# A change to a kernel

A Trainium2 kernel in Tile. Each change is traced through the code before it is run; then its result is given, and at the end why.

## The inputs

From the reference program:

~~~python
D_MODEL = 1024
BATCH = 1
SEQ = 512
DEPTH = 2
GRID_W = 64
CTX_LEN = 256
HEAD_DIM = 64
ROPE_BASE = 10000.0
NEG_INF = -1e30
EPS = 1e-6
POOL_WINDOWS = (2, 4, 8, 16)
POOL_GROUPS = 4
POOL_GROUP_DIM = 64
POOL_W = POOL_GROUPS * POOL_GROUP_DIM
NA_HEADS = 4
NA_ROWS = 8
NA_COLS = 16
NA_W = NA_HEADS * HEAD_DIM
SWA_HEADS = 4
SWA_KV_HEADS = 2
SWA_WINDOW = 128
SWA_BLOCK = 128
MLA_HEADS = 4
MLA_Q_RANK = 256
MLA_KV_RANK = 128
MLA_NOPE = 64
MLA_ROPE = 32
MLA_V = 64
MLA_Q_BLOCK = 128
MLA_SCALE = (MLA_NOPE + MLA_ROPE) ** -0.5
N_BRANCH = 4
BRANCH_W = 256
FFN_HIDDEN = -(-8 * D_MODEL // (3 * 256)) * 256
OFF_NA_K = 0
OFF_NA_V = OFF_NA_K + NA_W
OFF_SWA_K = OFF_NA_V + NA_W
OFF_SWA_V = OFF_SWA_K + SWA_KV_HEADS * HEAD_DIM
OFF_MLA_CKV = OFF_SWA_V + SWA_KV_HEADS * HEAD_DIM
OFF_MLA_KR = OFF_MLA_CKV + MLA_KV_RANK
KV_COLS = OFF_MLA_KR + MLA_ROPE
OFF_NA_Q = KV_COLS
OFF_SWA_Q = OFF_NA_Q + NA_W
OFF_MLA_CQ = OFF_SWA_Q + SWA_HEADS * HEAD_DIM
F32 = jnp.float32
def setup_inputs(seed: int = 0) -> dict:
    key = jax.random.key(seed)
    ks = jax.random.split(key, 24)
    D = D_MODEL
    L = DEPTH
    def nrm(k, shape, s):
        return jax.random.normal(k, shape, F32) * s
    return {
        "x": nrm(ks[0], (BATCH, SEQ, D), 1.0),
        "c": nrm(ks[1], (BATCH, D), 1.0),
        "ctx": nrm(ks[2], (BATCH, CTX_LEN, D), 1.0),
        "c_ctx": nrm(ks[3], (D,), 1.0),
        "ada_w": nrm(ks[4], (L, D, 6 * D), D ** -0.5),
        "ada_b": nrm(ks[5], (L, 6 * D), 0.01),
        "norm1_g": 1.0 + nrm(ks[6], (L, D), 0.1),
        "norm2_g": 1.0 + nrm(ks[7], (L, D), 0.1),
        "w_in": nrm(ks[8], (L, D, IN_COLS), D ** -0.5),
        "pool_w": nrm(ks[9], (L, POOL_GROUPS, POOL_GROUP_DIM, POOL_GROUP_DIM), POOL_GROUP_DIM ** -0.5),
        "pool_scale": 1.0 + nrm(ks[10], (L, POOL_W), 0.1),
        "na_rpb": nrm(ks[11], (L, NA_HEADS, 2 * NA_ROWS - 1, 2 * NA_COLS - 1), 0.1),
        "swa_sink": nrm(ks[12], (L, SWA_HEADS), 0.5),
        "mla_q_norm": 1.0 + nrm(ks[13], (L, MLA_Q_RANK), 0.1),
        "mla_kv_norm": 1.0 + nrm(ks[14], (L, MLA_KV_RANK), 0.1),
        "mla_w_uq": nrm(ks[15], (L, MLA_Q_RANK, MLA_HEADS * (MLA_NOPE + MLA_ROPE)), MLA_Q_RANK ** -0.5),
        "mla_w_uk": nrm(ks[16], (L, MLA_KV_RANK, MLA_HEADS, MLA_NOPE), MLA_KV_RANK ** -0.5),
        "mla_w_uv": nrm(ks[17], (L, MLA_KV_RANK, MLA_HEADS, MLA_V), MLA_KV_RANK ** -0.5),
        "w_branch": nrm(ks[18], (L, N_BRANCH, BRANCH_W, D), BRANCH_W ** -0.5),
        "w_out": nrm(ks[19], (L, D, D), D ** -0.5),
        "ffn_w1": nrm(ks[20], (L, D, FFN_HIDDEN), D ** -0.5),
        "ffn_w3": nrm(ks[21], (L, D, FFN_HIDDEN), D ** -0.5),
        "ffn_w2": nrm(ks[22], (L, FFN_HIDDEN, D), FFN_HIDDEN ** -0.5),
        "final_norm_g": 1.0 + nrm(ks[23], (D,), 0.1),
    }
def setup_inputs(seed=0):
    import zlib
    import numpy as np
    out = dict(_drawn_inputs(seed))
    spreads = {}
    factors = {'ada_b': 2.736, 'na_rpb': 8.0, 'swa_sink': 8.0, 'mla_q_norm': 8.0, 'mla_kv_norm': 3.281}
    for name, (base, spread) in spreads.items():
        noise = np.random.default_rng([zlib.crc32(name.encode()), seed]).standard_normal(out[name].shape)
        drawn = base * np.exp(spread * noise) if base else spread * noise
        out[name] = jnp.asarray(drawn.astype(out[name].dtype))
    for name, factor in factors.items():
        out[name] = (out[name] * factor).astype(out[name].dtype)
    return out
~~~

## The kernel

This version passes the check below. Parts that the changes do not touch are left out, as marked.

~~~python
from collections import deque
from contextlib import ExitStack, nullcontext
import numpy as np
import concourse.bass as bass
import concourse.tile as tile
from concourse import mybir
from concourse.masks import make_identity
from concourse._compat import with_exitstack
F32 = mybir.dt.float32
F32R = mybir.dt.float32r
I32 = mybir.dt.int32
AF = mybir.ActivationFunctionType
# ... lines 13 to 16 left out
D = 1024
NX = 512
NC_ = 256
NT = NX + NC_
KD = D // 128
# ... lines 22 to 32 left out
class Stream:
    def __init__(self):
        self.jobs, self.gen, self.job, self.late = deque(), None, None, []
    def add(self, run, load=None):
# ... lines 37 to 42 left out
    def defer(self, us, fn, key=None):
        self.late.append([us, fn, key])
    def need(self, *keys):
        while any(e[2] in keys for e in self.late):
            e = next(e for e in self.late if e[2] in keys)
            self.late.remove(e)
            e[1]()
    def flush(self):
        while self.late:
            self.late.pop(0)[1]()
    def step(self):
        if self.gen is None:
# ... lines 55 to 62 left out
        if us is None:
            self.job["done"], self.gen = True, None
            return 0.0
        for e in list(self.late):
            e[0] -= us
            if e[0] <= 0 and e in self.late:
                self.late.remove(e)
                e[1]()
        return us
    def until(self, job, late=True):
        while not job["done"]:
            self.step()
        if late:
            self.flush()
    def drain(self):
        while self.step() is not None:
            pass
        self.flush()
    def drive(self, gen):
        credit = 0.0
        for want in gen:
            credit += want
            while credit > 0:
                us = self.step()
                if us is None:
                    break
                credit -= us
@with_exitstack
def kernel_body(ctx: ExitStack, tc: tile.TileContext, a: dict, out: bass.AP):
    nc = tc.nc
    cp = ctx.enter_context(tc.tile_pool(name="cp", bufs=1))
    hp = ctx.enter_context(tc.tile_pool(name="hp", bufs=1))
    xp = ctx.enter_context(tc.tile_pool(name="xp", bufs=1))
    wp = ctx.enter_context(tc.tile_pool(name="wp", bufs=1))
    rp = ctx.enter_context(tc.tile_pool(name="rp", bufs=1))
    tp = ctx.enter_context(tc.tile_pool(name="tp", bufs=1))
    pp = ctx.enter_context(tc.tile_pool(name="pp", bufs=1, space=PSUM))
# ... lines 100 to 103 left out
        return rp.tile(shape, dtype, tag=tag, name=name, bufs=RBUFS[tag])
    def tmp(shape, dtype, name):
        return tp.tile(shape, dtype, tag="t", name=name, bufs=7)
    def psum(tag, name, n=512):
        return pp.tile([128, 512], F32, tag=tag, name=name, bufs={"mm": 3, "sc": 2, "tr": 2, "pv": 1}[tag])[:, :n]
    def act_copy(o, i, scale=1.0):
        nc.scalar.activation(out=o, in_=i, func=AF.Copy, scale=scale)
    def sub_hi(o, i, hi):
        nc.vector.tensor_tensor(out=o, in0=i, in1=hi.bitcast(F32), op=ALU.subtract)
    def mm3(ps, ah, al, bh, bl, start, stop):
        nc.tensor.matmul(ps, ah, bh, start=start, stop=False)
        nc.tensor.matmul(ps, ah, bl, start=False, stop=False)
        return nc.tensor.matmul(ps, al, bh, start=False, stop=stop).ins
    def split_w(raw, shape, name, tiles=None):
        hi, lo = tiles or (wp.tile(shape, F32R, tag="w" + t, name=name + t, bufs=4) for t in ("hi", "lo"))
        act_copy(hi, raw)
        cur["lo"].tensor_tensor(out=lo, in0=raw, in1=hi.bitcast(F32), op=ALU.subtract)
        return hi, lo
    def load_w(src, shape, name, tiles=None):
        raw = wp.tile(shape, F32, tag="wraw", name=name + "r", bufs=3)
        nc.sync.dma_start(raw, src)
        return split_w(raw, shape, name, tiles)
    def slab(w, c0, name, r0=0, kn=KD, keep=None):
        out = []
        for k in range(0, kn, 4):
            n = min(4, kn - k)
            src = w[r0 + 128 * k:r0 + 128 * (k + n), c0:c0 + 128].rearrange("(k p) c -> p k c", p=128)
            tiles = [big(keep, [128, n, 128], F32R, name + t) for t in ("hi", "lo")] if keep else None
            out.append((*load_w(src, [128, n, 128], name, tiles), k, n))
        return out
    def block(src, shape, name):
# ... lines 135 to 141 stand in the diff
        for hi, lo, k0, n in w:
            for j in range(n):
                hh, hl = h[k0 + j]
                cur["pe"] = mm3(ps, hi[:, j, :], lo[:, j, :], hh[:, s0:s1], hl[:, s0:s1], k0 + j == 0, k0 + j == kn - 1)
                if (j + 1) % step and j < n - 1:
                    continue
# ... lines 148 to 154 stand in the diff
            yield sum(us)
    def feat_job(w, c0, name, pieces, post):
        def run(ws):
            for p in pieces:
                ps = psum("mm", "ps_" + name, p[1] - p[0])
                yield from mm_piece(ps, ws, cur["h"], p)
                post(ps, p)
        return st.add(run, lambda: slab(w, c0, name))
    ident = cp.tile([128, 128], F32, name="ident")
    make_identity(nc, ident)
    ones = cp.tile([128, 128], F32, name="ones")
    nc.vector.memset(ones, 1.0)
    quads = cp.tile([128, 128], F32, name="quads")
    nc.vector.tensor_reduce(out=quads[:, 0:32], in_=ident.rearrange("p (q i) -> p i q", q=4), axis=AX.X, op=ALU.add)
    for q in range(1, 4):
        nc.vector.tensor_copy(quads[:, 32 * q:32 * q + 32], quads[:, 0:32])
    swm = cp.tile([128, 384], F32, name="swm")
    pedge = cp.tile([128, 2, 17], F32, name="pedge")
    sinkb = cp.tile([128, 2, 4], F32, name="sinkb")
    cols = cp.tile([128, 128], F32, name="cols")
    cols2 = cp.tile([128, 10], F32, name="cols2")
    mods = [cp.tile([128, 48, 2], F32, name=f"mod{l}") for l in range(2)]
    csp = cp.tile([128, KD, 4], F32R, name="csp")
    cs32 = cp.tile([128, KD, 2], F32, name="cs32")
    def c_ada(l, b):
        return cols[:, 48 * l + b:48 * l + b + 4]
    def c_norm(which, l, m):
        c0 = 96 + 16 * which + 8 * l + m
        return cols[:, c0:c0 + 4]
    def c_pool(l, i):
        return cols2[:, 2 * l + i:2 * l + i + 1]
# ... lines 186 to 190 left out
    def load_c():
        cr = tmp([8, 2, 128], F32, "cr")
# ... lines 193 to 195 left out
    def load_rows(parts):
        rows = tmp([128, 128], F32, "rows")
        n = 0
        for src in parts:
# ... lines 200 to 202 left out
    def turn_rows(rows, n, dst):
        ps = psum("sc", "ps_rows", n)
        nc.tensor.transpose(ps, rows[:n, :], ident[:n, :n])
        nc.vector.tensor_copy(dst, ps)
    def silu_c(cr):
        ct = tmp([8, 2, 128], F32, "ct")
# ... lines 209 to 211 left out
        ps = psum("sc", "ps_c", 16)
        for j in range(2):
            nc.tensor.transpose(ps[:, 8 * j:8 * j + 8], ct[:, j, :], ident[:8, :8])
        src = ps.rearrange("p (j k) -> p k j", j=2)
        nc.vector.tensor_copy(cs32, src)
        act_copy(csp[:, :, 0:2], src)
        sub_hi(csp[:, :, 2:4], src, csp[:, :, 0:2])
    def ada_cols(l, b0, src, nj):
# ... lines 220 to 228 left out
        kind, m = divmod(b0, KD)
        if kind in (1, 4):
            nc.vector.scalar_tensor_tensor(out=v, in0=v, scalar=1.0, in1=wide(c_norm(kind // 4, l, m)), op0=ALU.add, op1=ALU.mult)
        elif kind in (2, 5):
# ... lines 233 to 236 left out
    def ada_start():
        groups = (0, 8, 4, 12)
        steps = [(b0, k) for b0 in groups for k in range(KD)]
        w = {}
        def prepare(i):
# ... lines 242 to 247 left out
            w[i] = [rp.tile([128, 512], F32R, tag=t, name="ada" + t, bufs=3) for t in ("ph", "pl")]
            if i % 4 == 3:
                nc.vector.tensor_copy(w[i][0], raw)
            else:
                act_copy(w[i][0], raw)
            nc.vector.tensor_tensor(out=w[i][1], in0=raw, in1=w[i][0].bitcast(F32), op=ALU.subtract)
# ... lines 254 to 256 left out
        for i, (b0, k) in enumerate(steps):
            prepare(i + 4)
            if k == 0:
                ps = psum("tr", "ps_ada")
            wi = w.pop(i)
            n = 2 if i < 16 else 4
            if n == 2:
                nc.tensor.matmul(ps[0:2, :], cs32[:, k, :], wi, start=(k == 0), stop=(k == KD - 1))
            else:
                nc.tensor.matmul(ps[0:4, :], csp[:, k, :], wi[0], start=(k == 0), stop=False)
                nc.tensor.matmul(ps[0:4, :], csp[:, k, :], wi[1], start=False, stop=(k == KD - 1))
            yield
            if k == KD - 1:
                row = tmp([n, 512], F32, "adar")
                act_copy(row, ps[0:n, :])
                yield
                ps2 = psum("tr", "ps_adat", 4 * n)
# ... lines 274 to 283 left out
    def ada_rest():
        groups = [(0, b) for b in range(16, 48, 4)] + [(1, b) for b in range(0, 48, 4)]
        raws, loaded = {}, 0
        def load(n):
            nonlocal loaded
            while loaded < min(n, KD * len(groups)):
                (l, b0), k = groups[loaded // KD], loaded % KD
# ... lines 291 to 293 left out
        def finish(l, b0, nj, part):
            ps = psum("pv", "ps_ada", 32)
# ... lines 296 to 298 left out
            cur["groups"] += 1
        load(3)
        yield
        for i in range(KD * len(groups)):
            (l, b0), k = groups[i // KD], i % KD
# ... lines 304 to 306 left out
            if k == 0:
                acc = [psum("sc", "adaacc") for _ in range(nj)]
            if k == 2:
                ada_flush()
            with tc.issue_after(cur["after"]) if cur["after"] else nullcontext():
                for j in range(nj):
                    c = cs32[:, k, j:j + 1]
                    if k == 0:
                        nc.vector.tensor_scalar(out=acc[j], in0=raw, scalar1=c, scalar2=None, op0=ALU.mult)
                    else:
                        nc.vector.scalar_tensor_tensor(out=acc[j], in0=raw, scalar=c, in1=acc[j], op0=ALU.mult, op1=ALU.add)
            yield
            if k == KD - 1:
                part = cp.tile([128, 2, 16], F32, tag="adapart", name="adapart", bufs=1)
                for j in range(nj):
                    t = tmp([128, 512], F32, "adat")
                    nc.vector.transpose(t, acc[j])
                    nc.vector.tensor_reduce(out=part[:, j, :], in_=t.rearrange("p (c i) -> p c i", i=32), axis=AX.X, op=ALU.add)
                    if j == nj - 1:
                        cur["ada"] = lambda l=l, b0=b0, nj=nj, part=part: finish(l, b0, nj, part)
                    yield
        ada_flush()
    def ada_flush():
        if cur["ada"]:
            cur.pop("ada")()
            cur["ada"] = None
    def ada_all():
        yield from ada_start()
        yield from ada_rest()
    ada = ada_all()
    def ada_until(n):
        while cur["groups"] + (cur["ada"] is not None) < n:
            next(ada)
        ada_flush()
    def ada_run(n):
# ... lines 342 to 353 stand in the diff
            V.scalar_tensor_tensor(out=y, in0=t, scalar=1.5, in1=y, op0=ALU.add, op1=ALU.mult)
        return y
    def newton_col(v):
        hv, y, t = (cp.tile([128, 1], F32, tag=f"nc{c}", name=f"nc{c}", bufs=2) for c in "vyt")
        V = nc.vector
        V.tensor_scalar(out=t.bitcast(I32), in0=v.bitcast(I32), scalar1=1, scalar2=None, op0=ALU.logical_shift_right)
        V.tensor_scalar(out=y.bitcast(I32), in0=t.bitcast(I32), scalar1=-1, scalar2=0x5F3759DF, op0=ALU.mult, op1=ALU.add)
        V.tensor_scalar(out=hv, in0=v, scalar1=-0.5, scalar2=None, op0=ALU.mult)
        for _ in range(3):
            V.tensor_scalar(out=t, in0=y, scalar1=y, scalar2=hv, op0=ALU.mult, op1=ALU.mult)
            V.tensor_scalar(out=y, in0=t, scalar1=1.5, scalar2=y, op0=ALU.add, op1=ALU.mult)
        return y
    def square_add(acc, src, first):
        if first:
            nc.scalar.activation(out=acc, in_=src, func=AF.Square)
        else:
            sq = tmp([128, src.shape[1]], F32, "nsq")
            nc.scalar.activation(out=sq, in_=src, func=AF.Square)
# ... lines 372 to 381 stand in the diff
        cur["last"] = i.ins
        return dg
    def rstd_rows(dg, n, tag="sc"):
        ps = psum(tag, "ps_rstd", n)
        nc.tensor.matmul(ps, ones, dg, start=True, stop=True)
        return ps
    class Norm:
        def __init__(self, l, which, n):
            self.b = (0, 8) if which == 1 else (24, 32)
            self.l = l
            self.acc = big("c", [128, n], F32, "acc")
            self.dg = {}
        def squares(self, m, piece):
            s0, s1 = piece
            square_add(self.acc[:, s0:s1], cur["x"][m][:, s0:s1], m == 0)
        def stats(self, piece):
            s0, s1 = piece
            self.dg[piece] = rstd_diag(self.acc[:, s0:s1], s1 - s0, 1.0 / D)
        def apply(self, piece):
            s0, s1 = piece
            n, cond = s1 - s0, 0 if s0 < NX else 1
# ... lines 403 to 418 stand in the diff
    def new_x(name, n):
        return [xp.tile([128, n], F32, name=f"{name}{k}", tag=f"x{k}") for k in range(KD)]
    def x_half(t, j):
        rows = a["x"][0, 128 * t:128 * t + 128] if t < 4 else a["ctx"][0, 128 * (t - 4):128 * (t - 3)]
        return rows[:, 512 * j:512 * j + 512]
    def transposed(tiles, k, piece, name):
        s0, s1 = piece
        ps = psum("mm", name, s1 - s0)
        for t in range(s0 // 128, s1 // 128):
            nc.tensor.transpose(ps[:, 128 * t - s0:128 * t - s0 + 128], tiles[t][:, 128 * k:128 * k + 128], ident)
        return ps
    tm0 = []
    def load_tm(raw, l, k):
        for o, c0, n in ((0, O_NA_V, 256), (256, O_SWA_V, 128), (384, O_KR, 32)):
            nc.sync.dma_start(raw[:, o:o + n], a["w_in"][l][128 * k:128 * k + 128, c0:c0 + n])
    cur["h"] = new_h(0, 4)
    cr = load_c()
    rows = load_rows([rows_of(a[n]) for n in ("ada_b", "norm1_g", "norm2_g")])
    xt = []
    for t in range(6):
        xt.append([big("y" if t < 4 else "c", [128, 512], F32, "xt") for _ in range(2)])
        for j in range(2):
            nc.sync.dma_start(xt[t][j], x_half(t, j))
    for g in range(2):
        if g == 1:
            for k in range(3):
                raw = wp.tile([128, 416], F32, tag="wraw", name="tmr", bufs=3)
                load_tm(raw, 0, k)
                tm0.append(raw)
        for j in range(2):
            for k in range(KD):
# ... lines 450 to 459 left out
    for t0 in (0, 2, 4):
        for t in (t0, t0 + 1):
            for j in range(2):
                sq = tmp([128, 512], F32, "sq")
# ... lines 464 to 471 left out
        r = newton(ssum[:, c], 2, 1.0 / D)
# ... lines 473 to 476 left out
    def turn_xn(k, c):
        s0, s1 = (PL, PC)[c]
        ps = transposed([t[k // 4] for t in xt], k % 4, (s0, s1), "ps_xt")
        if c == 0:
            act_copy(xn[k][:, s0:s1], ps)
        else:
            nc.vector.tensor_copy(xn[k][:, s0:s1], ps)
    def start_h(k):
        for c, (s0, s1) in enumerate((PL, PC)):
            t = tmp([128, s1 - s0], F32, "nh")
            nc.vector.tensor_scalar(out=t, in0=xn[k][:, s0:s1], scalar1=mods[0][:, 8 + k, c:c + 1],
                                    scalar2=mods[0][:, k, c:c + 1], op0=ALU.mult, op1=ALU.add)
            hi, lo = (t_[:, s0:s1] for t_ in cur["h"][k])
            act_copy(hi, t)
            nc.gpsimd.tensor_tensor(out=lo, in0=t, in1=hi.bitcast(F32), op=ALU.subtract)
    ada_run(1)
    for k in range(KD):
        turn_xn(k, 0)
    ada_run(10)
    for k in range(KD):
        turn_xn(k, 1)
        ada_run(1)
    ada_run(2)
# ... lines 500 to 505 left out
    for l in range(2):
        last = l == 1
        w_in = a["w_in"][l]
        pieces = (PL,) if last else (PL, PC)
        split = ((0, 256), (256, 512)) if last else (PL, PC)
        TQ = NX if last else NT
        vst = dp.tile([NT, 384], F32, name=f"vst{l}")
        merged = [None] * KD
        mh = [None] * KD
        def pair(tag, n, name):
            return [big(tag, [128, n], F32R, name + t) for t in "hl"]
        kr = cp.tile([128, 6, 32], F32, name="kr", tag="kr")
        def tm_jobs():
# ... lines 519 to 526 left out
            def run(k, w):
                if k == 0:
                    ps.extend(psum(("mm", "mm", "mm", "sc", "sc", "tr" if last else "pv")[t], "ps_tm", 416) for t in range(6))
                hh, hl = cur["h"][k]
                for t in range(6):
                    c = slice(128 * t, 128 * t + 128)
                    mm3(ps[t], hh[:, c], hl[:, c], w[0], w[1], k == 0, k == KD - 1)
                yield 18 * 416 / 2400
                if k == KD - 1:
                    for t in range(6):
                        v = tmp([128, 416], F32, "tmv")
                        act_copy(v, ps[t])
                        nc.vector.tensor_copy(kr[:, t, :], v[:, 384:416])
                        nc.scalar.dma_start(vst[128 * t:128 * t + 128, :], v[:, 0:384])
            return [st.add(lambda w, k=k: run(k, w), lambda k=k: load(k)) for k in range(KD)]
        def load_v(src_fn, wait, key):
            raw = big("c", [128, 6, 2, 64], F32, "vraw")
            vs = []
            def halves():
                for e in range(2):
                    v = big("v", [128, 6, 128], F32R, "v")
                    act_copy(v[:, :, 0:64], raw[:, :, e, :])
# ... lines 549 to 566 left out
        def pool_job(i, ys):
            y, w_ = [], []
            def weights():
                if not w_:
                    if i == 1:
                        st.need("pool0")
                    wr = tmp([128, 128], F32, "pwr")
# ... lines 574 to 576 left out
                    w_.extend(cp.tile([128, 128], F32R, tag="pw" + t, name="pw" + t) for t in "hl")
                    act_copy(w_[0], wr)
                    sub_hi(w_[1], wr, w_[0])
                return w_
            def post(ps, piece):
# ... lines 582 to 589 left out
                act_copy(b0[:, 8:n + 8], ps)
                prev, lo, hi, both = b0, 1, n + 16, (1, 3)[i]
                for j in range((2, 4)[i]):
# ... lines 593 to 596 left out
                    else:
                        q = 1 << (j - 1)
                        lo, hi = lo + q, hi - q
                        x0, x1 = prev[rows, lo - q:hi - q], prev[rows, lo + q:hi + q]
                    nc.vector.tensor_tensor(out=dst[rows, lo:hi], in0=x0, in1=x1, op=ALU.add)
                    if j >= both:
                        act_copy(dst[0:64, 8:n + 8], prev[0:64, 8:n + 8])
# ... lines 604 to 606 left out
                nc.vector.scalar_tensor_tensor(out=m, in0=prev[:, 8:n + 8], scalar=pedge[:, i, 16:17], in1=u, op0=ALU.mult, op1=ALU.subtract)
                for e, c0 in ((0, 0), (8, n - 8)):
                    c = slice(c0, c0 + 8)
                    nc.vector.tensor_tensor(out=m[:, c], in0=prev[:, c0 + 8:c0 + 16], in1=pedge[:, i, e:e + 8], op=ALU.mult)
                    nc.vector.tensor_tensor(out=m[:, c], in0=m[:, c], in1=u[:, c], op=ALU.subtract)
                mhi, mlo = y[0][:, s0:s1], y[1][:, s0:s1]
                def halves():
                    w = weights()
                    act_copy(mhi, m)
                    sub_hi(mlo, m, mhi)
                    st.defer(2.0, lambda: project_(w), f"pool{i}")
                def project_(w):
                    ps2 = psum("pv", "ps_pw", n)
                    with tc.issue_after(cur["pe"]):
                        mm3(ps2, w[0], w[1], mhi, mlo, True, True)
                    sc = c_pool(l, i)
                    nc.scalar.activation(out=mhi, in_=ps2, func=AF.Copy, scale=sc)
                    nc.vector.scalar_tensor_tensor(out=mlo, in0=ps2, scalar=sc, in1=mhi.bitcast(F32), op0=ALU.mult, op1=ALU.subtract)
                st.defer(20.0, halves, f"pool{i}")
            return O_POOL + 128 * i, post
        def pool_jobs(ys):
            jobs = [pool_job(i, ys) for i in range(2)]
            if not last:
                return [feat_job(w_in, c0, "pool", pieces, post) for c0, post in jobs]
            def run(ws):
                ps = [psum("mm", "ps_pool") for _ in jobs]
# ... lines 633 to 636 left out
        def gate_job(i, y, m, before=None):
# ... lines 638 to 640 left out
            def run(w):
# ... lines 642 to 649 left out
                for s0, s1 in pieces:
                    n = s1 - s0
                    pg = psum("mm", "ps_gate", n)
                    yield from mm_piece(pg, w[0], cur["h"], (s0, s1))
                    py = psum("tr" if i == 3 else "mm", "ps_y", n)
                    for k in range(2):
                        mm3(py, w[1][0][:, k, :], w[1][1][:, k, :], y[k][0][:, s0:s1], y[k][1][:, s0:s1], k == 0, k == 1)
                    t = tmp([128, n], F32, "gt")
# ... lines 658 to 664 left out
                    if i == 3:
                        act_copy(mh[m][0][:, s0:s1], mg)
# ... lines 667 to 681 left out
        W_T0, W_T1, W_TR, W_PV = cur["wants"]
        def attend(heads):
            def turn(ps, ch, res):
# ... lines 685 to 690 left out
                for g0 in range(0, len(jobs), 4):
                    grp = jobs[g0:g0 + 4]
                    n = 128 * len(grp)
                    tr = psum("tr", "tr", n)
                    for j, (qi, c0) in enumerate(grp):
                        nc.tensor.transpose(tr[:, 128 * j:128 * j + 128], ps[qi][0][:, c0:c0 + 128], ident)
                    ph, pl = (rp.tile([128, 512], F32R, tag=t, name=t, bufs=3)[:, :n] for t in ("ph", "pl"))
                    act_copy(ph, tr)
                    sub_hi(pl, tr, ph)
# ... lines 700 to 702 left out
            def product(ch, where, probs, out):
                acc = psum("pv", "pv", 256)
# ... lines 705 to 728 left out
        def two_heads(y, head_of, view):
            box = []
            def out(e, acc):
# ... lines 732 to 735 left out
                act_copy(yf[r], acc[o])
                nc.vector.tensor_tensor(out=yf[r], in0=acc[r], in1=yf[r], op=ALU.add)
                if e == 1:
                    dst, i = view(y[0], yf)
                    act_copy(dst, i)
# ... lines 741 to 751 left out
        def ctx_att(score, v, e, sink=None, scale=1.0):
            def tile_p(i):
                s = psum("sc", "sc", 256)
# ... lines 755 to 757 left out
                if sink is not None:
# ... lines 759 to 762 left out
                nc.scalar.activation(out=p[:, :256], in_=s, func=AF.Exp, bias=nm, scale=scale, accum_out=sm)
                if sink is not None:
                    ex = stat("ex")
                    nc.scalar.activation(out=ex, in_=sink, func=AF.Exp, bias=nm)
# ... lines 767 to 771 left out
        def split_k(ps, piece, kd, kl, grid):
            s0, s1 = piece
            for e in range(2):
# ... lines 775 to 779 left out
                act_copy(dst[0], src)
                sub_hi(dst[1], src, dst[0])
                act_copy(kd[e][o, s0:s1], kd[e][r, s0:s1].bitcast(F32))
                nc.vector.tensor_copy(kl[e][o, s0:s1], kl[e][r, s0:s1].bitcast(F32))
        def split_q(ps, piece, q, grid):
            s0, s1 = piece
            for e in range(2):
# ... lines 787 to 792 left out
                act_copy(h_, src, 0.125)
                nc.vector.scalar_tensor_tensor(out=l_, in0=src, scalar=0.125, in1=h_.bitcast(F32), op0=ALU.mult, op1=ALU.subtract)
# ... lines 795 to 813 left out
        def na_bias(hd, nam):
            raw = tmp([128, 8, PADW], F32, "braw")
# ... lines 816 to 819 left out
            bt = big("c", [128, 3, 32, 8], F32, "bias")
# ... lines 821 to 824 left out
            st.defer(6.0, add, f"bias{hd // 2}")
            return bt
        def na_heads(pr, k, q, v, bias, y):
            kd, kl = k[0:2], k[2:4]
            def tile_p(e, b):
                st.need(f"bias{pr}")
                k0, nk, vv = NA_BLK[b]
                n = nk + NC_
                s = psum("sc", "sc")
# ... lines 834 to 837 left out
                nc.vector.tensor_tensor_reduce(out=p[:, :nk], in0=s[:, :nk], in1=bias[e][:, vv].rearrange("p j r -> p (j r)")[:, :nk],
# ... lines 839 to 843 left out
                nc.scalar.activation(out=p[:, nk:n], in_=s[:, nk:n], func=AF.Exp, bias=nm, accum_out=s2)
                nc.scalar.activation(out=p[:, :nk], in_=p[:, :nk], func=AF.Exp, bias=nm, accum_out=s1)
# ... lines 846 to 862 left out
            if not last:
                heads += two_heads(y, lambda e: ctx_att(lambda ps, i: qk(ps, q[e], NX + 128 * i, kd[e], kl[e], NX, NC_), v, e), nat_view(NX))
            return heads
        def rope_job(c0, name, pieces_, tab, post):
            def rotate(ps, piece):
# ... lines 868 to 870 left out
                f, t = tmp([128, 512], F32, "rf"), tmp([128, 512], F32, "rt")
                for r in range(0, 128, 32):
                    act_copy(t[r:r + 32], ps[r ^ 32:(r ^ 32) + 32])
# ... lines 874 to 894 left out
        def swa_heads(g, kd, kl, q, v, y):
            def tile_p(e, b):
# ... lines 897 to 900 left out
                sl, sx = psum("sc", "sc", nk), psum("sc", "sc", NC_)
# ... lines 902 to 912 left out
                nc.scalar.activation(out=p[:, nk:n], in_=sx, func=AF.Exp, bias=nm, accum_out=s2)
                nc.scalar.activation(out=p[:, :nk], in_=p[:, :nk], func=AF.Exp, bias=nm, accum_out=s1)
                nc.scalar.activation(out=ex, in_=sink, func=AF.Exp, bias=nm)
# ... lines 916 to 927 left out
            if not last:
# ... lines 929 to 931 left out
        def slab_uq(pr):
# ... lines 933 to 935 left out
            wh, wl = (wp.tile([128, 2, 2, 128], F32R, name="wq" + t, tag="w" + t, bufs=4) for t in ("hi", "lo"))
            for o0, i0, n in ((0, 0, 96), (96, 80, 16), (112, 64, 16)):
                for k in range(2):
                    act_copy(wh[:, k, :, o0:o0 + n], raw[:, k, :, i0:i0 + n])
                    sub_hi(wl[:, k, :, o0:o0 + n], raw[:, k, :, i0:i0 + n], wh[:, k, :, o0:o0 + n])
            return wh, wl
        def rope_keys():
            krt = tmp([128, 2, 4, 16], F32, "krt")
            nc.sync.dma_start(krt, a["k_kr"])
            t1, t2 = (tmp([128, 4, 16], F32, "krx") for _ in range(2))
# ... lines 946 to 950 left out
            nc.vector.tensor_tensor(out=x1, in0=x1, in1=t2, op=ALU.subtract)
            nc.vector.tensor_tensor(out=x2, in0=x2, in1=cs, op=ALU.mult)
            nc.vector.tensor_tensor(out=x2, in0=x2, in1=t1, op=ALU.add)
        def rope_rows_job(kt):
            def run(_):
                kt.extend([new_k(2), new_k(2)])
                for s0, s1 in (PL, PC):
                    ps = psum("sc", "ps_kr", s1 - s0)
                    for i in range(s0 // 128, s1 // 128):
                        nc.tensor.transpose(ps[0:32, 128 * i - s0:128 * i - s0 + 128], kr[:, i, :], ident)
                    act_copy(kt[0][0][64:96, s0:s1], ps[0:32])
# ... lines 962 to 966 left out
        def rms_jobs(c0, dst, pieces_, name):
            box, acc_ = [], {}
            def keep(i, ps, piece):
# ... lines 970 to 973 left out
                hi, lo = (t[:, s0:s1] for t in box[i])
                act_copy(hi, ps)
                sub_hi(lo, ps, hi)
                if i == 0:
                    acc_[piece] = tmp([128, n], F32, "nacc")
# ... lines 979 to 982 left out
                def stats():
                    dg = rstd_diag(acc, n, 1.0 / (128 * len(box)))
                    def rest():
                        rstd = rstd_rows(dg, n)
                        for j, b in enumerate(box):
                            hi, lo = (t[:, s0:s1] for t in b)
                            f = tmp([128, n], F32, "cf")
                            nc.vector.tensor_tensor(out=f, in0=hi.bitcast(F32), in1=lo.bitcast(F32), op=ALU.add)
                            nc.vector.scalar_tensor_tensor(out=f, in0=f, scalar=c_rms(l, len(box), j), in1=rstd, op0=ALU.mult, op1=ALU.mult)
                            act_copy(hi, f)
                            sub_hi(lo, f, hi)
# ... lines 994 to 997 left out
        def mla_q_job(pr, tab, cq):
            qs = []
            def run(wq):
                for e in range(2):
                    q = new_q()
                    qs.append(q)
                    for s0, s1 in pieces:
                        n = s1 - s0
                        ps = psum("tr", "ps_uq", n)
# ... lines 1007 to 1009 left out
                        if s0 == 0:
                            f, t = tmp([128, 512], F32, "qf"), tmp([128, 512], F32, "qt")
# ... lines 1012 to 1015 left out
                        act_copy(q[0][0:96, s0:s1], src)
# ... lines 1017 to 1019 left out
        def mla_k_job(pr, ck, kt):
            def run(wk):
                for s0, s1 in (PL, PC):
                    ps = psum("mm", "ps_uk", s1 - s0)
                    mm3(ps, wk[0], wk[1], ck[0][:, s0:s1], ck[1][:, s0:s1], True, True)
                    for e in range(2):
                        r = slice(64 * e, 64 * e + 64)
                        act_copy(kt[e][0][0:64, s0:s1], ps[r])
# ... lines 1028 to 1030 left out
        def mla_v_job(ck, vs):
            def run(wv):
                vs.extend(big("v", [128, 6, 128], F32R, "v") for _ in range(4))
                for t0 in range(0, 6, 2):
                    ps = psum("sc", "ps_uv").rearrange("p (t c) -> p t c", t=2)
# ... lines 1036 to 1038 left out
                    for e in range(4):
                        act_copy(vs[e][:, t0:t0 + 2, 0:64], ps[:, :, 64 * e:64 * e + 64])
# ... lines 1041 to 1044 left out
        def mla_heads(qs, kt, v, y):
# ... lines 1046 to 1048 left out
            def tile_p(e, b):
                sl, sx = psum("sc", "sc"), psum("sc", "sc", NC_)
# ... lines 1051 to 1059 left out
                nc.scalar.activation(out=p[:, :NX], in_=sl, func=AF.Exp, bias=nm, scale=MLA_SCALE, accum_out=s1)
                nc.scalar.activation(out=p[:, NX:NT], in_=sx, func=AF.Exp, bias=nm, scale=MLA_SCALE, accum_out=s2)
# ... lines 1062 to 1070 left out
            if not last:
                heads += two_heads(y, lambda e: ctx_att(lambda ps, i: qk3(ps, e, NX + 128 * i, NX, NC_), v, e, None, MLA_SCALE), nat_view(NX))
            return heads
        def mix():
# ... lines 1075 to 1077 left out
            bias, v = [], []
            def after_tm():
                v.extend((na_v(0, 4.0), na_v(1, 20.0)))
                rope_keys()
                cur["lo"] = nc.gpsimd
            if not last:
                cur["lo"] = nc.vector
                tm = tm_jobs()
                for k in range(4):
                    ada_run((10, 10, 0, 0)[k])
                    st.until(tm[k], False)
                for k in range(4, KD):
# ... lines 1090 to 1108 left out
            bias = [na_bias(e, nam) for e in range(2)]
            st.until(jk, False)
            v0, v1 = v
            st.defer(24.0, lambda: bias.extend(na_bias(2 + e, nam) for e in range(2)), "bias")
# ... lines 1113 to 1115 left out
            st.drive(attend(na_heads(0, k0, q0, v0, bias[0:2], y_na[0])))
# ... lines 1117 to 1123 left out
            st.need("bias")
            _, qs0 = swa_q_job(0, tab)
            jc, ck = rms_jobs(O_CKV, lambda: [pair("c", NT, "ck")], (PL, PC), "ckv")
            for m in range(5, KD):
                g = gate_job(0, y_pool, m)
            st.drive(attend(na_heads(1, k1, q1, v1, bias[2:4], y_na[1])))
# ... lines 1130 to 1155 left out
            for m in range(5, KD):
# ... lines 1157 to 1168 left out
        def turn_x(m):
# ... lines 1170 to 1173 left out
            if last:
                nc.sync.dma_start(x, xst[m])
                return
            for s0, s1 in (PL, PC):
                ps = psum("mm", "ps_xt", s1 - s0)
# ... lines 1179 to 1181 left out
                act_copy(x[:, s0:s1], ps)
        def before(m):
            if m == 1 and not last:
                cur["side"] = 1.4
            if m:
                turn_x(m - 1)
            if not last and m % 2 == 1 and m < 7:
                load_x(m // 2 + 1)
        def side_on(_):
            if not last:
                load_x(0)
            return
            yield
        st.add(side_on)
        for m in range(KD):
            gate_job(3, y_mla, m, before)
        def side_one(_):
            turn_x(KD - 1)
            if not last:
                ada_until(2)
            return
            yield
        st.add(side_one)
        def project_jobs(w, name, h_, b, new_norm, first, rest, r0=0, kn=KD):
            kept = {}
            nm = {}
            def add_x(ps, m, p):
                s0, s1 = p
                c = 0 if s0 < NX else 1
                x = cur["x"][m][:, s0:s1]
                nc.vector.scalar_tensor_tensor(out=x, in0=ps, scalar=mods[l][:, b + m, c:c + 1], in1=x, op0=ALU.mult, op1=ALU.add)
                if new_norm:
                    if not nm:
                        nm[0] = new_norm()
                    st.defer(1.5, lambda: nm[0].squares(m, p), p)
            def go(m, w_, ps_):
                for p in ps_:
                    ps = psum("tr" if b == 16 and p != first else "mm", "ps_" + name, p[1] - p[0])
                    yield from mm_piece(ps, w_, h_, p)
                    add_x(ps, m, p)
            def run(m, w_):
# ... lines 1223 to 1230 stand in the diff
                    st.defer(2.0, stats)
                    st.defer(5.5, apply, "norm")
            def stats():
                st.need(first)
                nm[0].stats(first)
            def apply():
                cur["h"] = new_h()
                nm[0].apply(first)
            def tail(m):
                yield from go(m, kept[m], rest)
                if m == KD - 1:
                    st.need("norm")
            for m in range(KD):
                keep = "y" if new_norm and rest and m in (4, 5) else None
                j = st.add(lambda w_, m=m: run(m, w_), lambda m=m, keep=keep: slab(w, 128 * m, name, r0, kn, keep))
            if new_norm and rest:
                for m in range(4, KD):
                    j = st.add(lambda _, m=m: tail(m))
            return j, nm
        _, nm2 = project_jobs(a["w_out"][l], "wo", mh, 16, lambda: Norm(l, 2, TQ), split[0], split[1:])
        def swiglu(g, p1, p3, p):
            s0, s1 = p
            t = tmp([128, s1 - s0], F32, "ft")
            nc.scalar.activation(out=t, in_=p1, func=AF.Tanh, scale=0.5)
            nc.vector.scalar_tensor_tensor(out=t, in0=t, scalar=1.0, in1=p1, op0=ALU.add, op1=ALU.mult)
            nc.vector.tensor_tensor(out=t, in0=t, in1=p3, op=ALU.mult)
            act_copy(g[0][:, s0:s1], t)
            sub_hi(g[1][:, s0:s1], t, g[0][:, s0:s1])
        def first_ffn_jobs(g):
            held = {}
            def first(w):
                held[0] = w
                g.append(pair("q", TQ, "g"))
                ps = [psum("mm", "ps_w13", split[0][1] - split[0][0]) for _ in range(2)]
                st.defer(1.0, stats, "stats")
                yield from together(ps, w, split[0])
                st.need("stats")
                nm2[0].apply(split[1])
                swiglu(g[0], *ps, split[0])
            def stats():
                st.need(split[1])
                nm2[0].stats(split[1])
            def one(i, q, w=None):
                if w:
                    held[1 + i] = w
                if i == 0 and q == 0:
                    g.append(pair("q", TQ, "g"))
                held["ps", i] = psum("mm", "ps_w13", split[q][1] - split[q][0])
                yield from mm_piece(held["ps", i], held[1 + i], cur["h"], split[q])
# ... lines 1280 to 1286 stand in the diff
                yield from together(ps, held[0], split[1])
                swiglu(g[0], *ps, split[1])
            st.add(first, lambda: [slab(a[n][l], 0, "w13", keep="y") for n in ("ffn_w1", "ffn_w3")])
            for i, n in enumerate(("ffn_w1", "ffn_w3")):
                st.add(lambda w, i=i: one(i, 0, w), lambda n=n: slab(a[n][l], 128, "w13"))
            for i in range(2):
                st.add(lambda _, i=i: one(i, 1))
            st.add(second)
        def ffn_jobs(c0, g, j):
            p1 = {}
            def run1(w):
                for p in pieces:
                    p1[p] = psum("mm", "ps_w1", p[1] - p[0])
                    yield from mm_piece(p1[p], w, cur["h"], p)
            def run3(w):
                g.append(pair("qkvc"[j // 2], TQ, "g"))
                for p in pieces:
                    ps = psum("mm", "ps_w3", p[1] - p[0])
                    yield from mm_piece(ps, w, cur["h"], p)
                    swiglu(g[j], p1[p], ps, p)
            st.add(run1, lambda: slab(a["ffn_w1"][l], c0, "w1"))
            st.add(run3, lambda: slab(a["ffn_w3"][l], c0, "w3"))
        xtok, rows = [[None] * 2 for _ in range(4)], {}
        def gate_rows():
            for n in "gf":
                rows[n] = [big("c", [128, 512], F32, "row" + n) for _ in range(2)]
            for j in range(2):
                nc.sync.dma_start(rows["f"][j], a["final_norm_g"][512 * j:512 * j + 512].rearrange("(o c) -> o c", o=1).broadcast_to([128, 512]))
                dg = tmp([128, 512], F32, "dg")
                for b in range(4):
                    c = 40 + 4 * j + b
                    nc.vector.tensor_scalar(out=dg[:, 128 * b:128 * b + 128], in0=ident, scalar1=mods[1][:, c, 0:1], scalar2=None, op0=ALU.mult)
                act_copy(rows["g"][j], rstd_rows(dg, 512))
        def turn_back(t, j):
            xtok[t][j] = big("y", [128, 512], F32, "xtok")
            ps = psum("mm", "ps_xb")
            for k in range(4):
                nc.tensor.transpose(ps[:, 128 * k:128 * k + 128], cur["x"][4 * j + k][:, 128 * t:128 * t + 128], ident)
            act_copy(xtok[t][j], ps)
# ... lines 1326 to 1333 left out
        def final_jobs(g, r0, n):
            late, acc = [], []
# ... lines 1336 to 1344 left out
            def add_x(t, j):
                x = xtok[t][j]
                p = tmp([128, 512], F32, "fp")
# ... lines 1348 to 1356 left out
            def run0(k, w):
                cur["lo"] = nc.vector
                late.append(load(1, k, [hp.tile([128, 512], F32R, name="w2t", tag=f"h{c}{k}") for c in "hl"]))
                cur["lo"] = nc.gpsimd
                if k == 0:
                    acc.extend(psum(("mm", "mm", "mm", "sc")[t], "ps_w2t") for t in range(4))
# ... lines 1363 to 1369 left out
            def run1(t):
                acc[t] = psum(("sc", "tr", "tr", "pv")[t], "ps_w2t")
                for k in range(n):
                    yield product(t, k, late[k])
# ... lines 1374 to 1376 left out
                r = newton_col(v)
                for j in range(2):
                    x = xtok[t][j]
                    if t < 2 or j == 0:
                        act_copy(x, x, r)
                    else:
                        nc.vector.tensor_scalar(out=x, in0=x, scalar1=r, scalar2=None, op0=ALU.mult)
                    (nc.sync, nc.scalar)[j].dma_start(out[0, 128 * t:128 * t + 128, 512 * j:512 * j + 512], x)
            ssq = cp.tile([128, 12], F32, tag="ssq", name="ssq")
            for k in range(n):
                st.add(lambda w, k=k: run0(k, w), lambda k=k: load(0, k))
            for t in range(4):
                st.add(lambda _, t=t: run1(t))
        hc0 = 0
        for part in PARTS:
            g = []
            end = hc0 + part == NH
            for j in range(part):
                if hc0 + j == 0:
                    first_ffn_jobs(g)
                elif hc0 + j > 1:
                    ffn_jobs(128 * (hc0 + j), g, j)
                if end and last:
                    turn_back_job(j, part)
            if end and last:
                final_jobs(g, 128 * hc0, part)
                break
            make = (lambda: Norm(1, 1, NT)) if end else None
            j, nm = project_jobs(a["ffn_w2"][l], "w2", g, 40, make, PL, pieces[1:], 128 * hc0, part)
            hc0 += part
        if last:
# ... lines 1408 to 1415 stand in the diff
    st.drain()
_INS = ["x", "c", "ctx", "c_ctx", "ada_w", "ada_b", "norm1_g", "norm2_g", "w_in", "pool_w", "pool_scale", "na_rpb", "swa_sink",
        "mla_q_norm", "mla_kv_norm", "mla_w_uq", "mla_w_uk", "mla_w_uv", "w_branch", "w_out", "ffn_w1", "ffn_w3", "ffn_w2",
        "final_norm_g"]
_OUTS = [((1, 512, 1024), "float32")]
def _angles(n, dim):
    t = np.arange(n)
    nf = dim // 4
    inv = np.power(np.float32(10000.0), (-np.arange(nf, dtype=np.float32) / np.float32(nf)).astype(np.float32)).astype(np.float32)
    row, col = (t // GRID_W).astype(np.float32), (t % GRID_W).astype(np.float32)
    ang = np.concatenate([row[:, None] * inv, col[:, None] * inv], axis=-1).astype(np.float64)
    return np.cos(ang).astype(np.float32), np.sin(ang).astype(np.float32)
def _constants():
    f = np.float32
    k = {}
    ch, sh = _angles(NX, 64)
    p = np.arange(128) % 64
    sgn = np.where(p < 32, -1, 1).astype(f)
    k["k_rope"] = np.stack([ch[:, p % 32].T, sh[:, p % 32].T * sgn[:, None]], axis=1).astype(f)
    cr, sr = _angles(NX, 32)
    m = np.ones((128, NX), f)
    j = np.arange(32)
    m[64:96] = cr[:, j % 16].T
    m[96:128] = sr[:, j % 16].T * np.where(j < 16, -1, 1).astype(f)[:, None]
    k["k_mrope"] = m
    k["k_kr"] = np.stack([t.reshape(4, 128, 16).transpose(1, 0, 2) for t in (cr, sr)], axis=1).astype(f)
    nam = np.full((128, 3, 32), -1e30, f)
    c16 = np.arange(128) // 8
    for v, (blk, first, nj) in enumerate(((0, 0, 24), (1, 8, 32), (3, 40, 24))):
        cq = 16 * blk + c16
        lo = np.clip(cq - 8, 0, 48)
        kc = first + np.arange(nj)
        ok = (kc[None] >= lo[:, None]) & (kc[None] < lo[:, None] + 16)
# ... lines 1449 to 1464 left out
def kernel(**inputs):
# ... lines 1466 to 1476 left out
    for i, (shape, dtype) in enumerate(_OUTS):
        outs.append(nc.dram_tensor(f"out_{i}_dram", shape, mybir.dt.from_np(np.dtype(dtype)), kind="ExternalOutput").ap())
# ... lines 1479 to 1482 left out
~~~

## The check

Each version is built for the chip and then run in the instruction-level simulator with its race detector on. The run must end, and the outputs must be finite and agree with the reference within bounds. A version can fail by a data race, a semaphore race, a deadlock, NaN or inf, wrong values, a read of memory that it has not written, or a refusal by the build. The simulator fills memory that was never written with NaN and refuses most reads of bytes that still belong to an earlier tile. Tile gives a tile its slot at its first write; tiles of one tag take their slots in the order in which the code first writes them, while other ready work may be reordered; a deadlock over slots is found when the kernel is built.

## Change 1, to the kernel above

~~~diff
--- before.py
+++ after.py
@@ -135,7 +135,7 @@
         tiles = [wp.tile(shape, F32R, tag="wb" + t, name=name + t, bufs=2) for t in ("hi", "lo")]
         return load_w(src, shape, name, tiles)
     st = Stream()
-    cur = {"ada": None, "side": 0.0, "credit": 0.0, "groups": 0, "after": None, "lo": nc.gpsimd, "wants": (1.3, 2.0, 1.3, 1.4)}
+    cur = {"ada": None, "cap": 6, "side": 0.0, "credit": 0.0, "groups": 0, "after": None, "lo": nc.gpsimd, "wants": (1.3, 2.0, 1.3, 1.4)}
     def mm_piece(ps, w, h, piece, step=4):
         kn = w[-1][2] + w[-1][3]
         s0, s1 = piece
@@ -148,7 +148,8 @@
                 cur["credit"] += cur["side"]
                 while cur["credit"] >= 1:
                     cur["credit"] -= 1
-                    ada_run(1)
+                    if cur["groups"] + (cur["ada"] is not None) < cur["cap"]:
+                        ada_run(1)
                 yield min(n, step) * 3 * (s1 - s0) / 2400
     def together(ps, ws, piece):
         for us in zip(*(mm_piece(p, w, cur["h"], piece, 1) for p, w in zip(ps, ws))):
@@ -342,12 +343,15 @@
         for _ in range(n):
             if next(ada, 0) == 0:
                 return
-    def newton(src, n, mean):
+    def newton(src, n, mean, room=None):
         v, y, t = (cp.tile([128, 8], F32, tag=f"nw{c}", name=f"nw{c}", bufs=2)[:, :n] for c in "vyt")
+        g = t
+        if room is not None:
+            y, g = room[:, 0:n], room[:, n:2 * n]
         V = nc.vector
         V.tensor_scalar(out=v, in0=src, scalar1=mean, scalar2=EPS, op0=ALU.mult, op1=ALU.add)
-        V.tensor_scalar(out=t.bitcast(I32), in0=v.bitcast(I32), scalar1=1, scalar2=None, op0=ALU.logical_shift_right)
-        V.tensor_scalar(out=y.bitcast(I32), in0=t.bitcast(I32), scalar1=-1, scalar2=0x5F3759DF, op0=ALU.mult, op1=ALU.add)
+        V.tensor_scalar(out=g.bitcast(I32), in0=v.bitcast(I32), scalar1=1, scalar2=None, op0=ALU.logical_shift_right)
+        V.tensor_scalar(out=y.bitcast(I32), in0=g.bitcast(I32), scalar1=-1, scalar2=0x5F3759DF, op0=ALU.mult, op1=ALU.add)
         for _ in range(3):
             V.scalar_tensor_tensor(out=t, in0=y, scalar=-0.5, in1=v, op0=ALU.mult, op1=ALU.mult)
             V.tensor_tensor(out=t, in0=t, in1=y, op=ALU.mult)
@@ -372,10 +376,10 @@
             nc.vector.tensor_tensor(out=acc, in0=acc, in1=sq, op=ALU.add)
     def rstd_diag(acc, n, mean):
         nt = n // 128
-        ps = psum("tr", "ps_ssq", 2 * nt)
+        ps = psum("tr", "ps_ssq", 6 * nt)
         for t in range(nt):
             nc.tensor.matmul(ps[:, 2 * t:2 * t + 2], acc[:, 128 * t:128 * t + 128], ones[:, 0:2], start=True, stop=True)
-        r = newton(ps, 2 * nt, mean)
+        r = newton(ps[:, 0:2 * nt], 2 * nt, mean, ps[:, 2 * nt:6 * nt])
         dg = tmp([128, n], F32, "dg")
         for t in range(nt):
             i = nc.vector.tensor_scalar(out=dg[:, 128 * t:128 * t + 128], in0=ident, scalar1=r[:, 2 * t:2 * t + 1], scalar2=None, op0=ALU.mult)
@@ -403,16 +407,11 @@
             rstd = rstd_rows(self.dg[piece], n, "tr")
             for k in range(KD):
                 sh, sc = (mods[self.l][:, b + k, cond:cond + 1] for b in self.b)
-                t = tmp([128, n], F32, "nh")
+                t = psum("sc", "nh", n)
                 nc.vector.scalar_tensor_tensor(out=t, in0=cur["x"][k][:, s0:s1], scalar=sc, in1=rstd, op0=ALU.mult, op1=ALU.mult)
                 hh, hl = (t_[:, s0:s1] for t_ in cur["h"][k])
-                if k % 2:
-                    nc.scalar.activation(out=t, in_=t, func=AF.Identity, bias=sh)
-                    act_copy(hh, t)
-                    (nc.gpsimd if k == 1 else nc.vector).tensor_tensor(out=hl, in0=t, in1=hh.bitcast(F32), op=ALU.subtract)
-                else:
-                    nc.scalar.activation(out=hh, in_=t, func=AF.Identity, bias=sh)
-                    nc.vector.scalar_tensor_tensor(out=hl, in0=t, scalar=sh, in1=hh.bitcast(F32), op0=ALU.add, op1=ALU.subtract)
+                nc.scalar.activation(out=hh, in_=t, func=AF.Identity, bias=sh)
+                nc.vector.scalar_tensor_tensor(out=hl, in0=t, scalar=sh, in1=hh.bitcast(F32), op0=ALU.add, op1=ALU.subtract)
     def new_h(k0=0, k1=KD):
         return [(hp.tile([128, NT], F32R, name=f"hh{k}", tag=f"hh{k}"), hp.tile([128, NT], F32R, name=f"hl{k}", tag=f"hl{k}"))
                 for k in range(k0, k1)]
@@ -1223,8 +1222,11 @@
                 late = new_norm and rest and m >= 4
                 if late:
                     kept[m] = w_
-                if late and m == KD - 1 and not last and b == 16:
+                if not last and b == 16 and m == KD - 1:
                     ada_until(6)
+                    cur["side"] = 0.0
+                elif new_norm and b == 40 and m == 0:
+                    ada_run(1000)
                     cur["side"] = 0.0
                 yield from go(m, w_, (first,) if late else (first, *rest))
                 if late and m == KD - 1:
@@ -1280,7 +1282,7 @@
                 if i:
                     swiglu(g[1], held["ps", 0], held["ps", 1], split[q])
                     if q == 0:
-                        cur["side"] = 0.0 if last else 0.75
+                        cur["side"], cur["cap"] = 0.0 if last else 0.75, 99
                         cur["after"] = cur["last"]
             def second(_):
                 ps = [psum("mm", "ps_w13", split[1][1] - split[1][0]) for _ in range(2)]
@@ -1408,8 +1410,6 @@
             break
         st.until(j)
         norm = nm[0]
-        ada_run(1000)
-        cur["side"] = 0.0
         xst = dp.tile([KD, 128, NX], F32, name="xst")
         for k in range(KD):
             nc.scalar.dma_start(xst[k], cur["x"][k][:, 0:NX])
~~~

### Trace

1. The hunks, in order.
   - `cur` gains `"cap": 6`.
   - `mm_piece` calls `ada_run(1)` only while `cur["groups"] + (cur["ada"] is not None) < cur["cap"]`.
   - `newton` takes `room`. With it, `y` and the shift target `g` are PSUM columns; `v` and `t` stay in `cp`.
   - `rstd_diag` widens `ps_ssq` (tag "tr", 2 banks) from `2*nt` to `6*nt` columns and passes the tail as `room`.
   - `Norm.apply` moves `nh` from tag "t" (SBUF) to tag "sc" (2 banks), with one path for all k.
   - The `run` of `project_jobs` rewrites the `ada_until(6)` condition and adds `ada_run(1000)` at m == 0 of the normed `w2` part.
   - `one` sets the cap to 99 together with `side`.
   - `ada_run(1000)` and `side = 0.0` go from after `st.until(j)`.

2. Shapes in `rstd_diag`. With n = 512, nt = 4: `ps` is 24 columns, matmuls write 0:8, `room` is 8:24, `y` is 8:16 and `g` is 16:24. With n = 256: 12 columns, `y` 4:8, `g` 8:12. These are disjoint and inside one 2 KiB bank. Each matmul has `start=True`, which clears bits but not data, and nothing accumulates, so the earlier columns survive.

3. Are the PSUM operands legal for VectorE? The Trainium skill's PSUM page allows at most one tensor input from PSUM, and writes of 4-byte dtypes.
   - `v` reads `ps`, writes SBUF.
   - The shift reads `v`, writes `g` as int32.
   - The next op reads `g` and writes `y`, one PSUM input.
   - In the loop, `in0=y, in1=v`, then `in0=t, in1=y`, then `in0=t, in1=y`: one PSUM input each, because `t` stays in SBUF.
   - The `dg` op takes `ident` from SBUF and `r[:, 2t:2t+1]` as a pointer scalar in PSUM; that page says pointer scalars do not count.
   
   All widths are 4 bytes, and no GpSimd op touches these columns.

4. First writes: is `g` or `y` read before written? The shift writes all n columns of `g`, the second op all of `y`. The call `newton(ssum[:, c], 2, 1.0 / D)` has room None and `g = t`, as before. The `nwy` tile is created but unwritten in the room case; a slot is taken at the first write, so it takes none.

5. Does `ps_ssq`, now held until the last `dg` op, starve "tr"? Its release needs DVE work and one "t" slot for `dg`. During layer 0 `wo`, `go` has at most one "tr" tile open for the PC piece (`"tr" if b == 16 and p != first`), so an open piece plus `ps_ssq` make two. `apply` comes later and its `rstd` waits for `ps_ssq`, whose release depends on nothing from `apply`. The earlier "t" tiles (`nsq`) are consumed in `square_add`. No cycle.

6. `apply` operands: the first op has `x` in SBUF and `rstd` in PSUM, output to `t` in PSUM. ScalarE then reads `t` and writes `hh`. The last DVE op reads `t` from PSUM and `hh` from SBUF. One PSUM input each time. The result is hi = round(t+sh), lo = (t+sh)-hi, the form the even k already used. The removed odd path had the GpSimd subtraction at k == 1; none remains that would read PSUM. `rstd` (tr) and `nh` (sc) are different banks, and Tile orders same-bank accesses.

7. Question: can "sc" be full when `apply` first writes `nh`? The `ada_rest` generator holds `acc = [psum("sc", "adaacc") ...]`, up to two tiles, from k == 0 until `nc.vector.transpose(t, acc[j])` after k == 7. If `apply` were emitted inside a group, `nh` would wait for `acc`. The later `adat` sits in tag "t" behind `ft` tiles that need `hh`, so a cycle is possible. All `apply` calls must therefore fall at a group boundary.

8. Layer 0, norm 2. From `before(1)` side is 1.4. `ada_run(1)` advances one yield and the cap is tested each time. With groups = 5 and the sixth group's last j emitted, `cur["ada"]` is set in that same yield, the sum is 6, and stepping stops. Both transposes are already in the code, so neither "sc" tile has a later access. At m == 7, `ada_until(6)` brings a slower run to the same point and flushes; side becomes 0. Could the old code overshoot 6? Possibly, but the cap prevents it now. `apply(first)` is deferred after this and forced by `st.need("norm")`. `nm2[0].apply(split[1])` runs inside `first`, before `one` sets 0.75 and 99. Both find no open group.

9. Layer 0's end: `w2` with `make` has new_norm true, b = 40. At m == 0, `ada_run(1000)` exhausts the generator: at most 14 groups remain, about 10 yields each, 140 at most. It ends with `ada_flush()`. Side is 0, so `stats` and `apply` later in this job find "sc" free, and `mods[1]` columns 0 to 15 are written first. The first branch takes b == 16 and the elif needs b == 40, so they do not clash. Earlier parts have `new_norm` None.

10. Did the cap delay `mods[0]` 40 to 47 past the first `w2` `add_x`? These need two groups, 20 yields, with the second flushed by k == 2 of the next group, about 23. After `one` switches side on: `one(·,1)` twice gives 4 credits, `second` 16 (step 1, two pieces), and each `ffn_jobs` index 8. `PARTS` is not printed. Already 4 indices give (20 + 16) · 0.75 = 27 steps, which suffices; the `"qkvc"[j // 2]` tags allow 8 indices, giving 51. This closes for any part of 4 or more; the exact value is unseen.

11. Layer 1: `split` is two halves of 256, `one` sets side to 0.0 and the generator is exhausted, so no `adaacc` is live. `w_out` there takes neither branch. Attention's "sc" tiles are consumed before `wo`. `apply` needs eight "sc" tiles in turn, each released by its own DVE read.

12. The moved burst at m == 0: are its inputs ready? It reads `cs32` and `ada_w`, and `cur["after"]` is an earlier DVE instruction, so `issue_after` makes no backward edge. Its raw tag is on unprinted lines; its group order is that of the passing kernel.

13. Weighing: operand rules hold, the columns are disjoint, and group boundaries are enforced wherever `nh` takes "sc". The riskiest access is `nh` against `adaacc`, closed by the cap test with `ada_until(6)` and by `ada_run(1000)` at m == 0. What remains is a slot cycle through unprinted lines. The forecast is a pass.

Verdict before the run: it passes the check (chance of passing: 80 in 100).

### Result

The version passed the check. It also gave the right result on a Trainium2 chip.

## Why change 1 passed

A near version deadlocked:

~~~text
DeadlockException: Deadlock detected!
Tile nh_8855 (needed by I-8856, InstTensorScalarPtr from kernel.py::410) is waiting for a slot of tag 'sc' of pool 'pp' (bufs=2); all of that tag's slots are held by adaacc_8575, adaacc_8576.
Tile w1hi_9225 (needed by I-9227, InstActivation from kernel.py::110) is waiting for a slot of tag 'whi' of pool 'wp' (bufs=4); all of that tag's slots are held by w13hi_8958, w13hi_8964, w13hi_9086, w13hi_9092.
Tile adaraw_9247 (needed by I-9248, InstDMACopy from kernel.py::292) is waiting for a slot of tag 'p' of pool 'rp' (bufs=3); all of that tag's slots are held by adaraw_8594, adaraw_9199, adaraw_9240.
[cut]
~~~

From that version to this one:

~~~diff
--- before.py
+++ after.py
@@ -136,5 +136,5 @@
         return load_w(src, shape, name, tiles)
     st = Stream()
-    cur = {"ada": None, "side": 0.0, "credit": 0.0, "groups": 0, "after": None, "lo": nc.gpsimd, "wants": (1.3, 2.0, 1.3, 1.4)}
+    cur = {"ada": None, "cap": 6, "side": 0.0, "credit": 0.0, "groups": 0, "after": None, "lo": nc.gpsimd, "wants": (1.3, 2.0, 1.3, 1.4)}
     def mm_piece(ps, w, h, piece, step=4):
         kn = w[-1][2] + w[-1][3]
@@ -149,5 +149,6 @@
                 while cur["credit"] >= 1:
                     cur["credit"] -= 1
-                    ada_run(1)
+                    if cur["groups"] + (cur["ada"] is not None) < cur["cap"]:
+                        ada_run(1)
                 yield min(n, step) * 3 * (s1 - s0) / 2400
     def together(ps, ws, piece):
@@ -1282,5 +1283,5 @@
                     swiglu(g[1], held["ps", 0], held["ps", 1], split[q])
                     if q == 0:
-                        cur["side"] = 0.0 if last else 0.75
+                        cur["side"], cur["cap"] = 0.0 if last else 0.75, 99
                         cur["after"] = cur["last"]
             def second(_):
~~~

The riskiest place is `t = psum("sc", "nh", n)`. Tag "sc" has two slots, and an open group of `ada_rest` takes them with `acc = [psum("sc", "adaacc") for _ in range(nj)]`, keeping them until the transposes after k == 7.

The near version has neither the cap nor its test, so `mm_piece` could step past the sixth group. `ada_until(6)` only runs forward to a count; it cannot close a seventh group already begun, and `cur["side"] = 0.0` then leaves that group half emitted. The message shows this: `nh_8855` waits for "sc", with both slots held by `adaacc_8575` and `adaacc_8576`. The group's remaining work stands later in the code; the printed part does not name the full cycle.

Here `cur["groups"] + (cur["ada"] is not None) < cur["cap"]` stops stepping in the yield that sets `cur["ada"]`, after both transposes are written. `ada_until(6)` brings a slow run to the same boundary. The cap becomes 99 only after both layer 0 norm 2 applies, and `ada_run(1000)` at m == 0 finishes the generator before the next norm.

Before the change `nh` used tag "t", so an open group did not contend with it for "sc". The deciding rule, slots granted in the written order of first writes, is the stated one of the check; the message agrees.

The trace in hindsight. The forecast was right. Steps 7 and 8 decided it: they name `nh` against `adaacc` on "sc" and the cap test that stops at a group boundary, which is the near version's deadlock.

Recounted: six groups cover columns 16 to 39 of `mods[0]`; the other two need 20 yields and a flush at about the 23rd; (20 + 16) · 0.75 = 27 and (20 + 48) · 0.75 = 51; 14 groups remain at the cap.

Step 8's open question, "Could the old code overshoot 6? Possibly", is settled for the near version: it did. Steps 10 and 12 rested on left-out lines, `PARTS` and the raw tag; for `adaraw_9247` the message shows the latter as 'p' of 'rp'. The passing run settles the doubt over the part size.

To carry over. When a tile moves to a tag that a side generator holds across yields, check that every first write of the new tile falls where the generator has written its last access to its own tiles. A run-until-at-least-n call does not ensure this unless something also stops the generator from passing n.
